# A change to a kernel

A Trainium2 kernel in Tile. Each change is traced through the code before it is run; then its result is given, and at the end why.

## The inputs

From the reference program:

~~~python
D_MODEL = 1024
BATCH = 1
SEQ = 256
DEPTH = 2
CHUNK = 64
CONV_CH = 512
CONV_WIDTH = 3
GLA_HEADS = 4
GLA_DK = 64
GLA_DV = 128
GLA_KW = GLA_HEADS * GLA_DK
GLA_VW = GLA_HEADS * GLA_DV
GATE_RANK = 16
GATE_NORMALIZER = 16.0
GATE_LOG_MIN = -1.0
MIX_WIDTH = CONV_CH + GLA_VW
IN_WIDTH = 3 * CONV_CH + 2 * GLA_KW + 2 * GLA_VW + GATE_RANK
IN_SPLITS = (
    CONV_CH,
    2 * CONV_CH,
    3 * CONV_CH,
    3 * CONV_CH + GLA_KW,
    3 * CONV_CH + 2 * GLA_KW,
    3 * CONV_CH + 2 * GLA_KW + GLA_VW,
    3 * CONV_CH + 2 * GLA_KW + 2 * GLA_VW,
)
D_FF = 2816
N_EXPERTS = 8
TOP_K = 2
D_FF_EXPERT = 2816
N_DENSE = (DEPTH + 1) // 2
N_MOE = DEPTH // 2
DEEPNORM_ALPHA = (2.0 * DEPTH) ** 0.25
DEEPNORM_BETA = (8.0 * DEPTH) ** -0.25
LN_EPS = 1e-5
RMS_EPS = 1e-6
N_A = DEPTH // 2
N_B = DEPTH - N_A
PLE_DIM = 256
FOX_HEADS = 16
FOX_HEAD_DIM = D_MODEL // FOX_HEADS
FOX_IN = 3 * D_MODEL + FOX_HEADS
FOX_GATE_BIAS = 3.0
MLA_HEADS = 16
QK_NOPE_DIM = 128
BLOCK_Q = 128
def setup_inputs(seed=0):
    out = dict(first_inputs(seed))
    for name, value in second_inputs(seed + 1).items():
        if name != "x":
            out[name + "_2"] = value
    return out
def setup_inputs(seed=0):
    import zlib
    import numpy as np
    out = dict(_drawn_inputs(seed))
    spreads = {}
    factors = {'gk_b': 8.0,
     'gla_norm_w': 5.828,
     'ple_b_gate_2': 8.0,
     'fox_b_f_2': 44.576,
     'mla_q_norm_2': 8.0,
     'kv_norm_2': 8.0}
    for name, (base, spread) in spreads.items():
        noise = np.random.default_rng([zlib.crc32(name.encode()), seed]).standard_normal(out[name].shape)
        drawn = base * np.exp(spread * noise) if base else spread * noise
        out[name] = __import__('jax').numpy.asarray(drawn.astype(out[name].dtype))
    for name, factor in factors.items():
        out[name] = (out[name] * factor).astype(out[name].dtype)
    return out
~~~

## The kernel

This version passes the check below. Parts that the changes do not touch are left out, as marked.

~~~python
from collections import deque
from contextlib import ExitStack
import concourse.bass as bass
import concourse.tile as tile
from concourse import mybir
from concourse.masks import make_identity
from concourse._compat import with_exitstack
F32 = mybir.dt.float32
F32R = mybir.dt.float32r
BF16 = mybir.dt.bfloat16
AF = mybir.ActivationFunctionType
ALU = mybir.AluOpType
AX = mybir.AxisListType
PSUM = bass.MemoryType.PSUM
P = 128
D = 1024
S = 256
KB = D // P
DFF = 2816
CW = 256
# ... lines 21 to 65 left out
        self.kern, self.src, self.sizes, self.extra, self.halves, self.raw = kern, src, sizes, extra, [], None
# ... lines 67 to 75 left out
    def __init__(self, kern, t, ps, cols, grow=None, mode="T", r=None):
        self.k, self.t, self.ps, self.cols, self.grow, self.mode = kern, t, ps, cols, grow, mode
# ... lines 78 to 138 left out
class Kern:
# ... lines 140 to 145 left out
        self.rawp = pool("rawp", 4)
        self.wp = pool("wp", 1)
        self.rowp = pool("rowp", 1)
        self.lnp = pool("lnp", 2)
        self.smp = pool("smp", 4)
        self.acp = pool("acp", 2)
        self.pacc = pool("pacc", 4, space=PSUM)
        self.pgu = pool("pgu", 2, space=PSUM)
# ... lines 154 to 166 left out
        self.rate, self.sched, self.at, self.ph = 1, "", 0, ''
        self.mod, self.pend, self.mp, self.known, self.memo = {}, deque(), None, set(), {}
        self.queue, self.ready, self.cur, self.live, self.parts = deque(), deque(), None, 0, 0
    def open_pool(self, name):
        self.mstack = ExitStack()
        self.mp = self.mstack.enter_context(self.tc.tile_pool(name=name, bufs=1))
    def close_pool(self):
        self.mstack.close()
        self.mp = None
    def raw(self, src, f=2048):
        t = self.rawp.tile([P, 2048], F32, tag="raw", name="raw")
# ... lines 178 to 182 left out
        self.sched, self.at, self.ph = TICKS.get(name, ""), 0, name
# ... lines 184 to 256 left out
    def mm3(self, out, xh, xl, yh, yl, first, last):
        mm = self.nc.tensor.matmul
        mm(out, xh, yh, start=first, stop=False)
        mm(out, xh, yl, start=False, stop=False)
        mm(out, xl, yh, start=False, stop=last)
    def split(self, h, l, src):
        self.nc.scalar.copy(h, src)
        self.nc.vector.tensor_tensor(out=l, in0=src, in1=h.bitcast(F32), op=ALU.subtract)
# ... lines 265 to 276 left out
    def to_T(self, t, cols, between=None):
        nc = self.nc
        ts = slice(t * P, t * P + P)
        pts = []
        for hf in range(2):
            pt = self.ptr.tile([P, 512], F32, tag="tr", name="pt")
# ... lines 283 to 286 left out
        for hf in range(2):
            ks = slice(hf * 4, hf * 4 + 4)
# ... lines 289 to 302 left out
    def ada_task(self, layer, vec, q):
        nc = self.nc
        def f():
# ... lines 306 to 309 left out
            def half(i):
                wk = w[:, i * D:(i + 1) * D]
                nc.vector.scalar_tensor_tensor(out=wk, in0=wk, scalar=1.0, in1=self.cond, op0=ALU.mult, op1=ALU.mult,
                                               accum_out=out[:, i:i + 1])
            half(0)
            def rest():
# ... lines 316 to 321 left out
            return rest
# ... lines 323 to 326 left out
    def row_of(self, g, tag):
        nc = self.nc
        row = self.rowp.tile([P, D], F32, tag=tag, name=tag)
        for hf in range(2):
            pt = self.ptr.tile([P, 512], F32, tag="tr", name="pt")
            for i in range(4):
                kb = hf * 4 + i
                nc.tensor.matmul(pt[:, i * P:(i + 1) * P], g[:, kb:kb + 1].to_broadcast([P, P]), self.ident,
                                 start=True, stop=True)
            nc.scalar.copy(row[:, hf * 512:hf * 512 + 512], pt)
# ... lines 337 to 342 left out
    def fold(self, gi, sc, sh, name):
        nc = self.nc
        g, b = self.cols[:, gi:gi + 8], self.cols[:, gi + 8:gi + 16]
        if sc is None:
# ... lines 347 to 353 left out
    def gate_up(self, lh, ll, wg, scale, free, mid=None):
        nc = self.nc
        ps = self.pgu.tile([P, 512], F32, tag="gu", name="gu")
        for kb in range(KB):
# ... lines 358 to 360 left out
            self.mm3(ps, lh(kb), ll(kb), wh[:, sl], wl[:, sl], kb == 0, kb == KB - 1)
# ... lines 362 to 367 left out
        sg = self.acp.tile([P, CW], F32, name="sg")
        nc.scalar.activation(out=sg, in_=ps[:, :CW], func=AF.Silu)
        h = self.acp.tile([P, S + 2], F32, tag="h", name="h")[:, :CW]
        nc.vector.scalar_tensor_tensor(out=h, in0=sg, scalar=scale, in1=ps[:, CW:], op0=ALU.mult, op1=ALU.mult)
        self.tick(self.rate)
        return h
    def gate_up_T(self, wg, i, scale, pool, free, mid=None):
        nc = self.nc
        ps = self.pgu.tile([P, 512], F32, tag="gu", name="gu")
        for kb in range(KB):
            u, hf = wg[kb // 4], (kb % 4) // 2
            wh, wl = u.halves[hf]
            for g in range(2):
                o = (kb % 2) * 512 + g * CW + i * P
                self.mm3(ps[:, g * S:(g + 1) * S], wh[:, o:o + P], wl[:, o:o + P], self.uh[:, kb, :], self.ul[:, kb, :],
# ... lines 383 to 389 left out
        sg = self.acp.tile([P, CW], F32, name="sg")
        nc.scalar.activation(out=sg, in_=ps[:, :S], func=AF.Silu)
        h = self.acp.tile([P, S + 2], F32, tag="h", name="h")[:, :S]
        nc.vector.scalar_tensor_tensor(out=h, in0=sg, scalar=scale, in1=ps[:, S:], op0=ALU.mult, op1=ALU.mult)
        self.tick(2)
        hh = pool.tile([P, S], F32R, name="fh", bufs=6)
        hl = pool.tile([P, S], F32R, name="fl", bufs=6)
        self.split(hh, hl, h)
        return hh, hl
    def turn(self, h):
# ... lines 400 to 402 left out
        hh = self.acp.tile([P, CW], F32R, name="hh")
        hl = self.acp.tile([P, CW], F32R, name="hl")
        self.split(hh, hl, tr[:, :CW])
        return hh, hl
    def down(self, part, wd, acc, first, last, free, norm=None, mid=None, then=None):
# ... lines 408 to 410 left out
        for i, hf in order:
            wh, wl = wd.halves[i]
            hh, hl = part(i)
            sl = slice(hf * 512, hf * 512 + 512)
            self.mm3(acc[hf], hh, hl, wh[:, sl], wl[:, sl], first and i == 0, last and i == 1)
# ... lines 416 to 496 left out
    def proj_tok(self, ps, t, units, kbs=range(KB), free=False, mid=None, width=512):
        ts = slice(t * P, t * P + P)
        for kb in kbs:
# ... lines 500 to 502 left out
            self.mm3(ps[:, :width], self.uh[:, kb, ts], self.ul[:, kb, ts], wh[:, sl], wl[:, sl], kb == 0,
# ... lines 504 to 510 left out
    def proj_T(self, ps, unit, off, m, stride=256, free=False):
        n = KB // len(unit.halves)
        for kb in range(KB):
            wh, wl = unit.halves[kb // n]
            sl = slice((kb % n) * stride + off, (kb % n) * stride + off + m)
            self.mm3(ps, wh[:, sl], wl[:, sl], self.uh[:, kb, :], self.ul[:, kb, :], kb == 0, kb == KB - 1)
# ... lines 517 to 520 left out
    def out_proj(self, units, y, acc, kbs, first, last, free, mid=None, ticks=8):
        for n, kb in enumerate(kbs):
            u, half = units[kb // 2], kb % 2
            for hf in range(2):
# ... lines 525 to 528 left out
                else:
                    (yh, yl), (wh, wl) = y(kb), u.halves[half]
                    self.mm3(acc[hf], yh, yl, wh[:, sl], wl[:, sl], *ends)
# ... lines 532 to 564 left out
    def gla_mixer(self, layer, done, start=None, before_out=None):
        nc, a = self.nc, self.a
        k = {}
        def consts():
# ... lines 569 to 578 left out
            gk2 = k["gk2"] = self.acp.tile([16, S], F32, tag="hh", name="gk2")
            nc.sync.dma_start(out=gk2, in_=a["gk_w2"][layer])
        def evac(t, n, ps):
            if n not in k:
                k[n] = self.lnp.tile([P, 2, 512], F32, tag="r", name="vg")
            if n == 0:
                nc.scalar.copy(k[0][:, t, :], ps)
                return
            sg = k[1]
            nc.scalar.activation(out=sg[:, t, :], in_=ps, func=AF.Silu)
        if start is not None:
# ... lines 590 to 618 left out
                    ps = self.pgu.tile([P, 512], F32, tag="gu", name="gu")
                    self.proj_tok(ps, t, un[2 * n:2 * n + 2], free=t == 1, mid=mid)
                    evac(t, n, ps)
        v, sg = k[0], k[1]
        mp = self.mp
        self.rows(ROW_LN1 + 2 * layer)
        ps = self.pgu.tile([P, 512], F32, tag="gu", name="gu")
        self.proj_T(ps[:16, :S], self.take(), 0, 16, stride=16, free=True)
        glow = self.acp.tile([16, S], F32, tag="hl", name="glow")
        nc.scalar.copy(glow, ps[:16, :S])
# ... lines 629 to 632 left out
        for pr in range(2):
# ... lines 634 to 648 left out
        for pr in range(2):
# ... lines 650 to 660 left out
        for pr in range(2):
# ... lines 662 to 670 left out
        else:
            yh = mp.tile([P, 4, S], F32R, name="yh")
            yl = mp.tile([P, 4, S], F32R, name="yl")
        st, yg = {}, {}
        parts = [lambda: self.gla_turn(kout, st), lambda: self.gla_states(v, e1, st)]
        for t in range(2):
            parts.append(lambda t=t: self.gla_scores(t, q, kin, k["mask"], yg))
            for o in range(2):
                parts.append(lambda t=t, o=o: self.gla_out(t, o, q, v, sg, st, yg))
# ... lines 680 to 682 left out
        for i in range(4):
            for m in range(3):
# ... lines 685 to 687 left out
                ps = self.pgu.tile([P, 512], F32, tag="gu", name="gu")
                self.proj_T(ps[:, :S], u, (n % 2) * P, P, free=n % 2 == 1)
                if m == 0:
                    cc = self.acp.tile([P, S], F32, tag="sg", name="cc")
                    nc.scalar.copy(cc, ps[:, :S])
                elif m == 1:
                    z = self.acp.tile([P, S + 2], F32, tag="h", name="z")
# ... lines 695 to 697 left out
                    zz = self.acp.tile([P, S + 2], F32, tag="h", name="zz")[:, :S]
# ... lines 699 to 703 left out
                else:
                    out = yf[:, i, :] if layer in WHOLE else zz
                    nc.vector.tensor_tensor(out=out, in0=ps[:, :S], in1=zz, op=ALU.mult)
                    if layer not in WHOLE:
                        self.split(yh[:, i, :], yl[:, i, :], zz)
# ... lines 709 to 714 left out
        for t in range(2):
            ts = slice(t * P, t * P + P)
            pt = self.ptr.tile([P, 512], F32, tag="tr", name="pt")
            for h in range(4):
                nc.tensor.transpose(pt[:, h * P:(h + 1) * P], yg[t][:, h * P:(h + 1) * P], self.ident)
            gw = self.cols[:, COL_GNW + layer:COL_GNW + layer + 1]
            yo = pt.rearrange("p (h i) -> p h i", h=4)
# ... lines 722 to 729 left out
        def y(t):
# ... lines 731 to 733 left out
            return lambda kb: ((yh[:, kb, ts], yl[:, kb, ts]) if kb < 4
# ... lines 735 to 771 left out
    def gla_turn(self, kout, st):
        nc = self.nc
        kt = st["kt"] = self.mp.tile([P, 2, 2, P], F32, tag="e2", name="kt")
        for t in range(2):
            pt = self.ptr.tile([P, 512], F32, tag="tr", name="pt")
            for pr in range(2):
                nc.tensor.transpose(pt[:, pr * P:(pr + 1) * P], kout[:, pr, t * P:(t + 1) * P], self.ident)
            nc.scalar.copy(kt[:, t].rearrange("p r d -> p (r d)"), pt[:, :S])
    def gla_states(self, v, eb, st):
        nc, kt = self.nc, st["kt"]
        st["st"] = s = self.mp.tile([P, 3, 2, P], F32, name="state")
        for n in range(3):
            t, o = n // 2, (n % 2) * 64
            pk = self.ptr.tile([P, 512], F32, tag="tr", name="pk")
            for pr in range(2):
                for hh in range(2):
                    h = pr * 2 + hh
                    nc.tensor.matmul(pk[hh * 64:hh * 64 + 64, pr * P:(pr + 1) * P],
                                     kt[o:o + 64, t, pr, hh * 64:hh * 64 + 64],
# ... lines 791 to 799 left out
    def gla_scores(self, t, q, kin, mask, yg):
        nc = self.nc
        ts = slice(t * P, t * P + P)
        yg[t] = self.mp.tile([P, 512], F32, tag=("bc", "e1")[t], name="y")
        scs = yg["s", t] = self.mp.tile([P, 2, 2, P], F32, tag="e3", name="scs")
        for o in (0, 1):
            os = slice(o * 64, o * 64 + 64)
            pscore = self.ptr.tile([P, 512], F32, tag="tr", name="pscore")
            for pr in range(2):
                nc.tensor.matmul(pscore[:, pr * P:(pr + 1) * P], kin[os, pr, ts], q[os, pr, ts],
# ... lines 810 to 812 left out
    def gla_out(self, t, o, q, v, sg, st, yg):
        nc = self.nc
        y, scs, s = yg[t], yg["s", t], st["st"]
        os = slice(o * 64, o * 64 + 64)
        po = self.pacc.tile([P, 512], F32, tag="acc", name="po")
        for pr in range(2):
            h = pr * 2 + o
            ps = slice(pr * P, pr * P + P)
            for n in (2 * t, 2 * t + 1):
# ... lines 822 to 824 left out
                if n > 0:
                    nc.tensor.matmul(po[r:r + 64, ps], q[os, pr, n * 64:n * 64 + 64], s[os, n - 1, pr, :],
                                     start=False, stop=True)
        ms = self.smp.tile([P, 4], F32, name="ms")
        for pr in range(2):
# ... lines 830 to 834 left out
        for pr in range(2):
            h = pr * 2 + o
            hs = slice(h * P, (h + 1) * P)
            nc.vector.scalar_tensor_tensor(out=y[:, hs], in0=sg[:, t, hs], scalar=rs[:, pr:pr + 1],
                                           in1=po[:, pr * P:(pr + 1) * P], op0=ALU.mult, op1=ALU.mult)
    def want_moe(self):
        gu, dn = self.a["moe_gu"], self.a["moe_dn"]
# ... lines 842 to 849 left out
    def moe_consts(self):
# ... lines 851 to 859 left out
        io32 = self.acp.tile([P, P], mybir.dt.int32, tag="sg", name="io32")
# ... lines 861 to 870 left out
        ps = self.ptr.tile([P, 512], F32, tag="tr", name="pr")
# ... lines 872 to 878 left out
    def moe(self, L, rank, sel, gc, bc, grow, done):
# ... lines 880 to 883 left out
        mp = self.mp
        sm = lambda name, shape: mp.tile(shape, F32, name=name)
        self.load_ahead(*[lambda: mp.tile([P, 1024], F32, tag="xs", name="xsr", bufs=5)] * 2,
                        lambda: self.rowp.tile([P, D], F32, tag="G", name="rawg"),
                        lambda: self.rowp.tile([P, D], F32, tag="B", name="rawb"))
        s1, s2, tmp, W, pos = (sm(n, [P, 2, 8]) for n in ("s1", "s2", "tmp", "W", "pos"))
        ps = self.pgu.tile([P, 512], F32, tag="gu", name="gu")
# ... lines 891 to 919 left out
        cuts = self.rowp.tile([P, 2, 2, CW], F32R, tag="cond", name="cuts")
# ... lines 921 to 929 left out
        def turn_choice(pr, So):
            for e in range(2):
                i = 2 * pr + e
                ST[i] = mp.tile([P, S], F32R, tag="ST", name="ST", bufs=3)
                pt = self.ptr.tile([P, 512], F32, tag="tr", name="pt")
                for t in range(2):
                    nc.tensor.transpose(pt[:, t * P:t * P + P], So[:, t, e * P:(e + 1) * P].bitcast(F32), self.ident)
                nc.scalar.copy(ST[i], pt[:, :S])
        def gather(pr, So, part):
            e = 2 * pr
            if part == 0:
                xs[e] = tuple(mp.tile([P, KB, P], F32R, tag="xs", name="xs", bufs=5) for _ in range(2))
                xs[e + 1] = mp.tile([P, KB, P], F32, tag="xs", name="xf", bufs=5)
            uu = self.lnp.tile([P, 2, S], F32, tag="ut", name="uu")
# ... lines 944 to 958 left out
            ks = slice(part * 2, part * 2 + 2)
            h, l = xs[e]
            nc.vector.tensor_copy(h[:, ks, :], uu[:, :, 0:P])
            nc.vector.tensor_tensor(out=l[:, ks, :], in0=uu[:, :, 0:P], in1=h[:, ks, :].bitcast(F32), op=ALU.subtract)
            nc.vector.tensor_copy(xs[e + 1][:, ks, :], uu[:, :, P:])
        def split_second(e):
            f = xs[e]
            h = mp.tile([P, KB, P], F32R, tag="xs", name="xs", bufs=5)
            nc.scalar.copy(h, f)
            l = mp.tile([P, KB, P], F32R, tag="xs", name="xs", bufs=5)
            nc.vector.tensor_tensor(out=l, in0=f, in1=h.bitcast(F32), op=ALU.subtract)
            xs[e] = h, l
        def combine(e, acc):
            st = ST.pop(e)
            y = {}
            def cut(q):
                y[q] = cuts[:, q % 2, 0, :], cuts[:, q % 2, 1, :]
                self.split(*y[q], acc[q // 2][:, (q % 2) * CW:(q % 2) * CW + CW])
            def add(q):
                sl = slice(q * CW, q * CW + CW)
                yh, yl = y.pop(q)
                pc = self.pgu.tile([P, 512], F32, tag="gu", name="comb")
                for t in range(2):
                    ts = slice(t * P, t * P + P)
                    ps = pc[:, t * CW:t * CW + CW]
                    nc.tensor.matmul(ps, st[:, ts], yh, start=True, stop=False)
                    nc.tensor.matmul(ps, st[:, ts], yl, start=False, stop=True)
# ... lines 986 to 998 left out
        def base(t):
            rh = end["h", t] = mp.tile([P, D], F32R, tag="xs", name="rh", bufs=5)
            rl = end["l", t] = (cuts.rearrange("p a b c -> p (a b c)") if t else
                                mp.tile([P, D], F32R, tag="xs", name="rl", bufs=5))
            self.split(rh, rl, racc[t])
        def slot_weights(e):
# ... lines 1005 to 1011 left out
            nc.scalar.copy(end["i"], self.ident)
        def sums():
# ... lines 1014 to 1020 left out
            for n in ("h", "l"):
                end[n] = mp.tile([P, D], F32R, tag="xs", name="y" + n, bufs=5)
        def share(acc, hf):
            sl = slice(hf * 512, hf * 512 + 512)
            f = self.lnp.tile([P, 4, P], F32, tag="ut", name="yf").rearrange("p a b -> p (a b)")
            nc.vector.scalar_tensor_tensor(out=f, in0=acc[hf], scalar=end["w"][:, 0:1],
                                           in1=grow()[:, sl], op0=ALU.mult, op1=ALU.mult)
            self.split(end["h"][:, sl], end["l"][:, sl], f)
# ... lines 1029 to 1052 left out
        racc = [self.lnp.tile([P, D], F32, tag="r", name="racc") for _ in range(2)]
# ... lines 1054 to 1058 left out
        for i in range(n + 1):
# ... lines 1060 to 1106 left out
            if i:
# ... lines 1108 to 1112 left out
                if j == NCH - 1 and e < NE - 1:
                    cut, add = combine(e, acc.pop(e))
                    for q in range(5):
                        todo.append((cut, add, q))
# ... lines 1117 to 1121 left out
    def overflow(self, mp, cmi, gc, bc, W, pos, racc, ov):
# ... lines 1123 to 1127 left out
        ut = mp.tile([P, KB, P], F32, tag="xs", name="uto", bufs=5)
        wov = [mp.tile([P, D], F32, tag="xs", name="wov", bufs=5) for _ in range(2)]
        ps = self.pgu.tile([P, 512], F32, tag="gu", name="gu")
        acc = self.acc2()
        tr = self.ptr.tile([P, 512], F32, tag="tr", name="trh")
        sg = self.acp.tile([P, CW], F32, name="sg")
        h = self.acp.tile([P, S + 2], F32, tag="h", name="h")[:, :CW]
        hT = self.acp.tile([P, CW], F32, tag="hh", name="hT")
# ... lines 1136 to 1138 left out
        def tile(t):
            ts = slice(t * P, t * P + P)
            xn = wov[0]
            nc.vector.tensor_tensor(out=xn.rearrange("p (k i) -> p k i", k=KB), in0=self.uh[:, :, ts].bitcast(F32),
                                    in1=self.ul[:, :, ts].bitcast(F32), op=ALU.add)
            for kb in range(KB):
                nc.tensor.transpose(tr[:, :P], xn[:, kb * P:(kb + 1) * P], self.ident)
                nc.scalar.activation(out=ut[:, kb, :], in_=tr[:, :P], func=AF.Identity,
                                     scale=gc[:, kb:kb + 1], bias=bc[:, kb:kb + 1])
            with tc.For_i(0, 8, 1) as e:
                for j in range(NCH):
                    for kq in range(4):
                        g = load(wov[kq % 2], a["moe_gu"][bass.ds(e, 1), j, kq // 2], (kq % 2) * 1024)
                        for kb in (2 * kq, 2 * kq + 1):
                            nc.tensor.matmul(ps, ut[:, kb, :], g[:, (kb % 2) * 512:(kb % 2) * 512 + 512],
                                             start=kb == 0, stop=kb == KB - 1)
                    d = [load(wov[i], a["moe_dn"][bass.ds(e, 1), j], i * 1024) for i in range(2)]
                    nc.scalar.activation(out=sg, in_=ps[:, :CW], func=AF.Silu)
                    nc.vector.tensor_tensor(out=h, in0=ps[:, CW:], in1=sg, op=ALU.mult)
                    for i in range(2):
                        nc.tensor.transpose(tr[:, i * P:(i + 1) * P], h[:, i * P:(i + 1) * P], self.ident)
                    nc.scalar.copy(hT, tr[:, :CW])
                    for i in range(2):
                        for hf in range(2):
                            nc.tensor.matmul(acc[hf], hT[:, i * P:(i + 1) * P], d[i][:, hf * 512:hf * 512 + 512],
                                             start=j == 0 and i == 0, stop=j == NCH - 1 and i == 1)
                for hf in range(2):
                    sl = slice(hf * 512, hf * 512 + 512)
                    nc.vector.scalar_tensor_tensor(out=racc[t][:, sl], in0=acc[hf], scalar=ov[:, t, 0:1],
                                                   in1=racc[t][:, sl], op0=ALU.mult, op1=ALU.add)
                nc.vector.tensor_copy(nx[:, 0:7], ov[:, t, 1:8])
                nc.vector.tensor_copy(ov[:, t, 0:7], nx[:, 0:7])
# ... lines 1171 to 1173 left out
    def att_consts(self):
        nc, cp = self.nc, self.cp
        mb = self.acp.tile([P, P], F32, tag="sg", name="maskf")
# ... lines 1177 to 1179 left out
        self.maskb = cp.tile([P, P], BF16, name="maskb")
        nc.gpsimd.tensor_copy(self.maskb, mb)
        self.identb = cp.tile([P, P], BF16, name="identb")
        nc.gpsimd.tensor_copy(self.identb, self.ident)
        self.identr = cp.tile([16, 16], F32R, name="identr")
        nc.scalar.copy(self.identr, self.ident[:16, :16])
    def softmax(self, Sx, cum, scale):
        nc = self.nc
        m = self.smp.tile([P, 2], F32, name="m")
        nb = self.smp.tile([P, 2], F32, name="nb")
        sm = self.smp.tile([P, 2], F32, name="sm")
        sl = (slice(0, P), slice(P, 3 * P))
        for t in range(2):
            nc.vector.reduce_max(out=m[:, t:t + 1], in_=Sx[:, sl[t]], axis=AX.X)
        if cum is None:
            nc.vector.tensor_scalar(out=nb, in0=m, scalar1=-scale, scalar2=None, op0=ALU.mult)
# ... lines 1196 to 1202 stand in the diff
        nc.vector.reciprocal(sm, sm)
        for t in range(2):
# ... lines 1205 to 1216 stand in the diff
        mm = self.nc.tensor.matmul
        mm(out[:, 0:P], v(0), pT[:, 0:P], start=True, stop=True)
        mm(out[:, P:2 * P], v(0), pT[:, P:2 * P], start=True, stop=False)
        mm(out[:, P:2 * P], v(1), pT[:, 2 * P:3 * P], start=False, stop=True)
    def want_fox(self):
        w = self.a["fox_in"]
# ... lines 1223 to 1229 left out
    def fox(self, done, row):
# ... lines 1231 to 1233 left out
        def values(t, hf):
# ... lines 1235 to 1239 left out
            ps = self.pgu.tile([P, 512], F32, tag="gu", name="gu")
            self.proj_tok(ps, t, uv[2 * hf:2 * hf + 2], free=t == 1, mid=mid)
            if t not in v:
                v[t] = self.lnp.tile([P, D], F32, tag="r", name="v")
            nc.scalar.copy(v[t][:, hf * 512:hf * 512 + 512], ps)
# ... lines 1245 to 1247 left out
        mp = self.mp
        self.rows(row)
        ps = self.pgu.tile([P, 512], F32, tag="gu", name="gu")
        values(1, 1)
        self.proj_T(ps[:16, :S], self.take(), 0, 16, stride=16, free=True)
        f = self.acp.tile([16, S], F32, tag="hh", name="f")
        e = self.acp.tile([16, S], F32, tag="hl", name="e")
# ... lines 1255 to 1260 left out
        one = self.acp.tile([16, S], F32, tag="hl", name="one")
        nc.gpsimd.memset(one, 1.0)
        cum = self.acp.tile([16, S], F32, tag="hh", name="cum")
        nc.vector.tensor_tensor_scan(out=cum, data0=one, data1=f, initial=0.0, op0=ALU.mult, op1=ALU.add)
        nq = mp.tile([16, 3 * P], F32, tag="prob", bufs=2, name="nq")
        nc.vector.tensor_scalar(out=nq[:, 0:P], in0=cum[:, 0:P], scalar1=-1.0, scalar2=None, op0=ALU.mult)
        nc.vector.tensor_scalar(out=nq[:, P:3 * P], in0=cum, scalar1=-1.0, scalar2=None, op0=ALU.mult)
        nqh = mp.tile([16, 3 * P], F32R, name="nqh")
        nql = mp.tile([16, 3 * P], F32R, name="nql")
        self.split(nqh, nql, nq)
        cumt = mp.tile([P, 2, 16], F32, name="cumt")
        yh = mp.tile([P, 8, S], F32R, name="yh")
        yl = mp.tile([P, 8, S], F32R, name="yl")
        def turn_cum():
            pt = self.ptr.tile([P, 512], F32, tag="tr", name="pt")
            for t in range(2):
                nc.tensor.transpose(pt[:, t * 16:t * 16 + 16], cum[:, t * P:(t + 1) * P], self.ident[:16, :16])
            nc.vector.tensor_copy(cumt.rearrange("p t h -> p (t h)"), pt[:, :32])
        def proj(pr):
            u = self.take()
            q = self.acp.tile([P, S], F32, tag="sg", name="q")
            k = self.acp.tile([P, S + 2], F32, tag="h", name="k")[:, :S]
            ps = self.pgu.tile([P, 512], F32, tag="gu", name="gu")
# ... lines 1284 to 1286 left out
            ps = self.pgu.tile([P, 512], F32, tag="gu", name="gu")
            self.proj_T(ps[:, :S], u, P, P, free=True)
            nc.scalar.copy(k, ps[:, :S])
            self.tick()
            return q, k
        def scores(pr, q, k, between):
            ps = []
            for o in range(2):
                if o:
                    between()
                h = 2 * pr + o
                os = slice(o * 64, o * 64 + 64)
                Sx = self.pacc.tile([P, 512], F32, tag="acc", name="score")
                lb = self.identr[:, h:h + 1].to_broadcast([16, P])
                mm = nc.tensor.matmul
                mm(Sx[:, 0:3 * P], lb, nqh, start=True, stop=False)
                mm(Sx[:, 0:3 * P], lb, nql, start=False, stop=False)
                mm(Sx[:, 0:P], q[os, 0:P], k[os, 0:P], start=False, stop=False)
                mm(Sx[:, P:3 * P], q[os, P:S], k[os, :], start=False, stop=False)
                mm(Sx[:, 0:P], self.identb, self.maskb, start=False, stop=False)
                mm(Sx[:, 2 * P:3 * P], self.identb, self.maskb, start=False, stop=True)
                ps.append(self.softmax(Sx, cumt[:, :, h], 1.0))
            return ps
        def value(pr, pTs):
            po = self.pgu.tile([P, 512], F32, tag="gu", name="gu")
# ... lines 1312 to 1314 left out
            self.split(yh[:, pr, :], yl[:, pr, :], po[:, :S])
        def y(t):
            ts = slice(t * P, t * P + P)
            return lambda kb: (yh[:, kb, ts], yl[:, kb, ts])
        qk, pTs = proj(0), None
        turn_cum()
        for pr in range(8):
            ps = scores(pr, *qk, lambda: pTs and value(pr - 1, pTs))
# ... lines 1323 to 1329 left out
            pTs = [self.prob_T(p) for p in ps]
# ... lines 1331 to 1334 left out
    def rms_T(self, src, n, gcol, h, l, t):
        nc = self.nc
        cn = self.lnp.tile([P, 4, P], F32, tag="ut", name="cn").rearrange("p a b -> p (a b)")
# ... lines 1338 to 1342 left out
        def rest():
            pt = self.ptr.tile([P, 512], F32, tag="tr", name="pt")
            nb = n // P
            ts = slice(t * P, t * P + P)
            for i in range(nb):
                nc.tensor.transpose(pt[:, i * P:(i + 1) * P], cn[:, i * P:(i + 1) * P], self.ident)
            cf = self.lnp.tile([P, 4, P], F32, tag="ut", name="cf")[:, :nb, :]
            for i in range(nb):
                nc.scalar.activation(out=cf[:, i, :], in_=pt[:, i * P:(i + 1) * P], func=AF.Identity,
                                     scale=self.cols[:, gcol + i:gcol + i + 1])
            nc.vector.tensor_copy(h[:, :, ts], cf)
            nc.vector.tensor_tensor(out=l[:, :, ts], in0=cf, in1=h[:, :, ts].bitcast(F32), op=ALU.subtract)
        return rest
    def want_kv(self):
        for k in range(2):
            self.want(self.a["kv_dn"][k], (640, 640))
    def shared_kv(self, t):
        nc, a = self.nc, self.a
# ... lines 1361 to 1369 stand in the diff
        ts = slice(t * P, t * P + P)
        ps = self.pgu.tile([P, 512], F32, tag="gu", name="gu")
        self.proj_tok(ps, t, self.ukv, free=t == 1, width=320)
        kr = self.acp.tile([P, 2, 64], F32, tag="hh", name="kr")
        t1 = self.acp.tile([P, 64], F32, tag="hl", name="t1")
        c, s = cs[:, 0:32], cs[:, 32:64]
        x1, x2 = ps[:, 256:288], ps[:, 288:320]
        tt = nc.vector.tensor_tensor
        tt(out=t1[:, 0:32], in0=x2, in1=s, op=ALU.mult)
        tt(out=t1[:, 32:64], in0=x1, in1=s, op=ALU.mult)
        tt(out=kr[:, 0, 0:32], in0=x1, in1=c, op=ALU.mult)
        tt(out=kr[:, 0, 32:64], in0=x2, in1=c, op=ALU.mult)
        tt(out=kr[:, 0, 0:32], in0=kr[:, 0, 0:32], in1=t1[:, 0:32], op=ALU.subtract)
        tt(out=kr[:, 0, 32:64], in0=kr[:, 0, 32:64], in1=t1[:, 32:64], op=ALU.add)
        nc.vector.tensor_copy(kr[:, 1, :], kr[:, 0, :])
        fin = self.rms_T(ps[:, :256], 256, COL_KVN, self.ckh, self.ckl, t)
# ... lines 1386 to 1392 stand in the diff
        a = self.a
        for k in range(2):
            self.want(a["mla_dq"][k], (768, 768))
        for g in range(10):
            if g > 1:
                self.want(a["mla_o"][g - 2])
            if g < 8:
                self.want(a["kv_up"][g], (1024,))
                self.want(a["mla_uq"][g], (768, 384))
    def mla(self, done, row):
        nc, tc, a = self.nc, self.tc, self.a
        scale = 192.0 ** -0.5
        c = {}
        def opened():
# ... lines 1407 to 1413 stand in the diff
            e = self.smp.tile([P, 4], F32, name="m")
            nc.scalar.activation(out=e, in_=self.neghalf, func=AF.Exp)
            c["cqh"] = mp.tile([P, 3, S], F32R, name="cqh")
            c["cql"] = mp.tile([P, 3, S], F32R, name="cql")
        ud = self.take(2)
        def down_q(t, mid=None):
            ps = self.pgu.tile([P, 512], F32, tag="gu", name="gu")
            self.proj_tok(ps, t, ud, free=t == 1, width=384, mid=mid)
            return self.rms_T(ps[:, :384], 384, COL_QN, c["cqh"], c["cql"], t)
        def val(kv):
            v = self.mp.tile([P, 2, 2 * P], F32, name="v", bufs=2)
            kvh, kvl = kv.halves[0]
            ps = self.pgu.tile([P, 512], F32, tag="gu", name="gu")
            for t in range(2):
                ts = slice(t * P, t * P + P)
                for kb in range(2):
                    sl = slice(kb * 512 + 256, kb * 512 + 512)
                    self.mm3(ps[:, t * S:(t + 1) * S], self.ckh[:, kb, ts], self.ckl[:, kb, ts], kvh[:, sl],
                             kvl[:, sl], kb == 0, kb == 1)
            nc.scalar.copy(v.rearrange("p t d -> p (t d)"), ps)
            return v
        def keys(kv):
            wh, wl = kv.halves[0]
            ps = self.pgu.tile([P, 512], F32, tag="gu", name="gu")
            for h in range(2):
                for kb in range(2):
# ... lines 1440 to 1449 stand in the diff
                sl = slice((kb % 2) * 384 + o, (kb % 2) * 384 + o + m)
                self.mm3(ps, wh[:, sl], wl[:, sl], c["cqh"][:, kb, :], c["cql"][:, kb, :], kb == 0, kb == 2)
# ... lines 1452 to 1490 stand in the diff
            h = z % 2
# ... lines 1492 to 1498 stand in the diff
        uo, acc = {}, {}
        def out(z, t, free):
            if z // 2 not in uo:
                uo[z // 2] = self.take()
            if t not in acc:
                acc[t] = self.acc2()
            wh, wl = uo[z // 2].halves[z % 2]
            yh, yl = ys[z]
            ts = slice(t * P, t * P + P)
            for hf in range(2):
                sl = slice(hf * 512, hf * 512 + 512)
                self.mm3(acc[t][hf], yh[:, ts], yl[:, ts], wh[:, sl], wl[:, sl], z == 0, z == 15)
# ... lines 1511 to 1514 left out
        v, qr, qn, kn, us = {0: val(kv)}, {}, {}, {}, {0: uq}
        self.tick(0)
        self.nxt()
        kn[0] = keys(kv)
# ... lines 1519 to 1525 left out
        f1()
        kn[1] = keys(kv)
        self.tick(0)
        qr[0], rest = rope(uq)
        qn[0] = queries(uq)
        rest()
# ... lines 1532 to 1538 stand in the diff
            self.tick(0)
            if z > 1:
                out(z - 2, 0, False)
            self.tick()
            if h == 0 and g < 7:
                if g + 1 not in us:
                    kv, us[g + 1] = self.take(2)
                qr[g + 1], rest = rope(us[g + 1])
            if h == 1 and g < 7:
                qn[g + 1] = queries(us[g + 1])
            self.tick(0)
            if 1 < z < hold + 2:
                out(z - 2, 1, True)
            self.tick()
            if h == 0 and g < 7:
                rest()
                if g + 1 not in v:
                    v[g + 1] = val(kv)
# ... lines 1557 to 1563 stand in the diff
        out(15, 0, False)
        n0 = done(0, acc[0])
        n0.stats()
        n0.scale_all()
        for z in range(hold + 1, 16):
            out(z, 1, True)
            self.tick()
# ... lines 1571 to 1581 left out
    def ple(self, i, done, row):
        nc, a = self.nc, self.a
        c = {}
        def opened():
# ... lines 1586 to 1588 left out
            pT = mp.tile([P, 2 * S], F32, name="pT")
            nc.sync.dma_start(out=pT, in_=a["ple_p"][i])
            ph = c["ph"] = mp.tile([P, 2 * S], F32R, name="ph")
            pl = c["pl"] = mp.tile([P, 2 * S], F32R, name="pl")
            self.split(ph, pl, pT)
        ug = self.take(4)
        d = {}
        def gate(t, hf, mid=None):
            ps = self.pgu.tile([P, 512], F32, tag="gu", name="gu")
            self.proj_tok(ps, t, ug[2 * hf:2 * hf + 2], free=t == 1, mid=mid)
            sl = slice(hf * 512, hf * 512 + 512)
            if t not in d:
                d[t] = self.mp.tile([P, D], F32, tag="delta", name="delta", bufs=2)
            nc.vector.tensor_tensor(out=d[t][:, sl], in0=ps, in1=self.pleb[:, sl], op=ALU.add)
            nc.scalar.activation(out=d[t][:, sl], in_=d[t][:, sl], func=AF.Sigmoid)
        def emb(t, hf):
            sl = slice(hf * 512, hf * 512 + 512)
            ps = self.pacc.tile([P, 512], F32, tag="acc", name="pp")
            for kb in range(2):
                wh, wl = c["up"].halves[kb]
                ks = slice(kb * S + t * P, kb * S + t * P + P)
                self.mm3(ps, c["ph"][:, ks], c["pl"][:, ks], wh[:, sl], wl[:, sl], kb == 0, kb == 1)
# ... lines 1611 to 1637 left out
    def load_ahead(self, *tiles):
# ... lines 1639 to 1641 left out
        for i, u in enumerate(units[-len(tiles) // 2:]):
            u.raw = []
            for m in range(2):
                t = tiles[2 * i + m]()
                self.nc.sync.dma_start(out=t, in_=u.src[:, m * 1024:m * 1024 + 1024])
                u.raw.append(t)
    def plan_first(self):
# ... lines 1649 to 1656 left out
        for u, n in zip(units, (1,) * 8 + (2, 2) + (0,) * 3 + (1, 0) * 16 + (0,) + (1,) * 11 + (0,) * 6):
            self.queue.append(u)
# ... lines 1659 to 1661 left out
            LOG.setdefault("q", []).append(n)
            for _ in range(min(n, len(tasks))):
                self.queue.append(tasks.popleft())
# ... lines 1665 to 1678 left out
    def first(self):
# ... lines 1680 to 1682 left out
        self.cond = self.row_of(self.condc, "cond")
# ... lines 1684 to 1692 left out
        for t in range(2):
            z = self.lnp.tile([P, KB, P], F32, tag="r", name="xT")
            for hf in range(2):
                pt = self.ptr.tile([P, 512], F32, tag="tr", name="pt")
                for i in range(4):
                    kb = hf * 4 + i
                    nc.tensor.transpose(pt[:, i * P:(i + 1) * P], x[:, t, kb * P:(kb + 1) * P], self.ident)
                nc.scalar.copy(z[:, hf * 4:hf * 4 + 4, :].rearrange("p k t -> p (k t)"), pt)
            xT.append(z)
        self.moe_consts()
        self.att_consts()
        def modulate(q, t):
            sc, sh = self.mod[0, 1], self.mod[0, 0]
            ks = slice(2 * q, 2 * q + 2)
            ut = xT[t][:, ks, :]
# ... lines 1708 to 1711 left out
            self.split(self.uh[:, ks, ts], self.ul[:, ks, ts], ut)
# ... lines 1713 to 1736 left out
        class Norm1(Norm):
            def logits(self, hf):
                k = self.k
                if hf == 0:
                    self.lg = k.pgu.tile([P, 512], F32, tag="gu", name="lg")
                pt = k.ptr.tile([P, 512], F32, tag="tr", name="pt")
                ut = k.lnp.tile([P, 4, P], F32, tag="ut", name="ut")
                for i in range(4):
                    kb = hf * 4 + i
                    nc.tensor.transpose(pt[:, i * P:(i + 1) * P], self.r[:, kb * P:(kb + 1) * P], k.ident)
                nc.scalar.copy(ut.rearrange("p i t -> p (i t)"), pt)
# ... lines 1748 to 1750 left out
            def settle(self):
# ... lines 1752 to 1759 left out
                gt = k.acp.tile([P, 8, 8], F32, tag="sg", name="gt")
                eq = k.acp.tile([P, 8, 8], F32, tag="sg", name="eq")
# ... lines 1762 to 1778 left out
            def scales(self):
                ts = slice(self.t * P, self.t * P + P)
                for hf in range(2):
                    sl = slice(hf * 512, hf * 512 + 512)
                    self.scale(sl)
                    nc.scalar.copy(self.k.uh[:, hf * 4:hf * 4 + 4, ts],
                                   self.r[:, sl].rearrange("p (k i) -> p k i", k=4))
            def low(self):
                k, ts = self.k, slice(self.t * P, self.t * P + P)
                for hf in range(2):
                    ks = slice(hf * 4, hf * 4 + 4)
                    nc.vector.tensor_tensor(out=k.ul[:, ks, ts],
                                            in0=self.r[:, hf * 512:hf * 512 + 512].rearrange("p (k i) -> p k i", k=4),
                                            in1=k.uh[:, ks, ts].bitcast(F32), op=ALU.subtract)
# ... lines 1793 to 1809 left out
    def second(self, layers=range(2)):
# ... lines 1811 to 1814 left out
        for l in layers:
            n = 4 * l + 5
            i = 4 * l
            rest = {}
            if l == 1:
                self.nxt()
                rest[0] = self.shared_kv(0)
            def early(i):
                rest[i - 1]()
                if i == 1:
                    rest[1] = self.shared_kv(1)
# ... lines 1826 to 1834 left out
            def hook(j):
                if j == 3:
                    self.rows(ROW_LNB + 2 * (i + 2))
                if j == 4:
                    self.pleb = self.rowp.tile([P, D], F32, tag="grow", name="pleb")
# ... lines 1840 to 1859 left out
def _layout(inputs):
# ... lines 1861 to 1877 left out
    c.append(np.pad(g("fox_b_f_2")[0], (0, P - 16))[:, None])
# ... lines 1879 to 1889 left out
    r.append(np.pad(g("gla_norm_w").reshape(-1), (0, D - 256)))
    r.append(g("c")[0])
# ... lines 1892 to 1909 left out
    for l in range(2):
        w = wi[l]
        cb, cc, ch, q, k, v, gg, lo = np.split(w, [512, 1024, 1536, 1792, 2048, 2560, 3072], axis=1)
# ... lines 1913 to 1915 left out
        us.append(np.concatenate([rhs(vg) if l else rows2(vg), lhs(q), lhs(k), lhs(conv)]))
        low.append(lo.reshape(8, P, 16).transpose(1, 0, 2).reshape(P, 128))
# ... lines 1918 to 1952 left out
    A["rope_T"] = np.stack([np.concatenate([cos.T] * 4), np.concatenate([-sin.T, sin.T] * 2)])
# ... lines 1954 to 1969 left out
~~~

## The check

Each version is built for the chip and then run in the instruction-level simulator with its race detector on. The run must end, and the outputs must be finite and agree with the reference within bounds. A version can fail by a data race, a semaphore race, a deadlock, NaN or inf, wrong values, a read of memory that it has not written, or a refusal by the build. The simulator fills memory that was never written with NaN and refuses most reads of bytes that still belong to an earlier tile. Tile gives a tile its slot at its first write; tiles of one tag take their slots in the order in which the code first writes them, while other ready work may be reordered; a deadlock over slots is found when the kernel is built.

## Change 1, to the kernel above

~~~diff
--- before.py
+++ after.py
@@ -1196,7 +1196,7 @@
         else:
             nc.vector.tensor_tensor(out=m, in0=m, in1=cum, op=ALU.add)
             nc.vector.tensor_tensor(out=nb, in0=cum, in1=m, op=ALU.subtract)
-        pr = self.mp.tile([P, 3 * P], F32, name="prob", bufs=2)
+        pr = self.mp.tile([P, 3 * P], F32, name="prob", bufs=2 if cum is not None else 1)
         for t in range(2):
             nc.scalar.activation(out=pr[:, sl[t]], in_=Sx[:, sl[t]], func=AF.Exp, scale=scale, bias=nb[:, t:t + 1],
                                  accum_out=sm[:, t:t + 1])
@@ -1205,12 +1205,12 @@
             nc.vector.tensor_scalar(out=pr[:, sl[t]], in0=pr[:, sl[t]], scalar1=sm[:, t:t + 1], scalar2=None,
                                     op0=ALU.mult)
         return pr
-    def prob_T(self, pr):
+    def prob_T(self, pr, bufs=2):
         nc = self.nc
         pt = self.ptr.tile([P, 512], F32, tag="tr", name="ptp")
         for i in range(3):
             nc.tensor.transpose(pt[:, i * P:(i + 1) * P], pr[:, i * P:(i + 1) * P], self.ident)
-        pT = self.mp.tile([P, 3 * P], F32, name="pT", bufs=2)
+        pT = self.mp.tile([P, 3 * P], F32, name="pT", bufs=bufs)
         nc.scalar.copy(pT, pt[:, :3 * P])
         return pT
     def pv(self, out, v, pT):
@@ -1361,9 +1361,8 @@
         if t == 0:
             ck = self.rowp.tile([P, 2, 2, S], F32R, tag="grow", name="ck")
             self.ckh, self.ckl = ck[:, 0], ck[:, 1]
-            kr = self.rowp.tile([P, 3, S], F32, tag="cond", name="krope")
-            self.krT, self.cosT, self.sinT = kr[:, 0, :], kr[:, 1, :], kr[:, 2, :]
-            nc.sync.dma_start(out=kr[:, 1:3, :], in_=a["rope_T"].rearrange("a p s -> p a s"))
+            krT = self.rowp.tile([P, 2, S], F32R, tag="cond", name="krT")
+            self.krh, self.krl = krT[:, 0], krT[:, 1]
             self.ukv = self.take(2)
         cs = self.acp.tile([P, 64], F32, tag="sg", name="cs")
         nc.sync.dma_start(out=cs, in_=a["rope_tok"][:, t, :])
@@ -1386,7 +1385,7 @@
         def rest():
             pt = self.ptr.tile([P, 512], F32, tag="tr", name="pt")
             nc.tensor.transpose(pt[:, :P], kr.rearrange("p a r -> p (a r)"), self.ident)
-            nc.scalar.copy(self.krT[:, ts], pt[:, :P])
+            self.split(self.krh[:, ts], self.krl[:, ts], pt[:, :P])
             fin()
         return rest
     def want_mla(self):
@@ -1407,7 +1406,10 @@
             self.nxt()
             self.open_pool("mla")
             mp = self.mp
-            perm = c["perm"] = mp.tile([P, P], F32, name="perm")
+            kr = self.lnp.tile([P, 2 * S + P], F32, tag="r", name="krope")
+            self.cosT, self.sinT = kr[:, 0:S], kr[:, S:2 * S]
+            nc.sync.dma_start(out=kr[:, :2 * S].rearrange("p (a s) -> p a s", a=2), in_=a["rope_T"].rearrange("a p s -> p a s"))
+            perm = c["perm"] = kr[:, 2 * S:]
             for b in range(4):
                 s = b ^ 1
                 nc.gpsimd.tensor_copy(perm[:, b * 32:b * 32 + 32], self.ident[:, s * 32:s * 32 + 32])
@@ -1440,10 +1442,11 @@
                     sl = slice(kb * 512 + h * P, kb * 512 + h * P + P)
                     self.mm3(ps[:, h * S:(h + 1) * S], wh[:, sl], wl[:, sl], self.ckh[:, kb, :], self.ckl[:, kb, :],
                              kb == 0, kb == 1)
-            kn = self.mp.tile([P, 2, S], F32, name="kn", bufs=2)
-            nc.scalar.copy(kn.rearrange("p h s -> p (h s)"), ps)
+            kh = self.mp.tile([P, 2, S], F32R, name="kh", bufs=2)
+            kl = self.mp.tile([P, 2, S], F32R, name="kl", bufs=2)
+            self.split(kh.rearrange("p h s -> p (h s)"), kl.rearrange("p h s -> p (h s)"), ps)
             kv.free_all()
-            return kn
+            return kh, kl
         def up_q(ps, uq, o, m):
             for kb in range(3):
                 wh, wl = uq.halves[kb // 2]
@@ -1452,39 +1455,39 @@
         def rope(uq):
             ps = self.pgu.tile([P, 512], F32, tag="gu", name="gu")
             up_q(ps[:, :S], uq, 256, P)
+            qh, ql = (self.mp.tile([P, S], F32R, name=n, bufs=2) for n in ("qrh", "qrl"))
             xr = self.acp.tile([P, S], F32, tag="hh", name="xr")
             nc.scalar.copy(xr, ps[:, :S])
-            qr = self.mp.tile([P, S], F32, name="qr", bufs=2)
+            qr = self.acp.tile([P, S], F32, tag="hl", name="qr")
             nc.vector.tensor_tensor(out=qr, in0=ps[:, :S], in1=self.cosT, op=ALU.mult)
             def rest():
                 pr = self.pgu.tile([P, 512], F32, tag="gu", name="pr")
                 nc.tensor.matmul(pr[:, :S], c["perm"], xr, start=True, stop=True)
-                x2 = self.acp.tile([P, S], F32, tag="hl", name="x2")
+                x2 = self.acp.tile([P, S], F32, tag="hh", name="x2")
                 nc.vector.tensor_tensor(out=x2, in0=pr[:, :S], in1=self.sinT, op=ALU.mult)
                 nc.vector.tensor_tensor(out=qr, in0=qr, in1=x2, op=ALU.add)
-            return qr, rest
+                self.split(qh, ql, qr)
+            return (qh, ql), rest
         def queries(uq):
             ps = self.pgu.tile([P, 512], F32, tag="gu", name="gu")
             qn = []
             for h in range(2):
                 up_q(ps[:, h * S:(h + 1) * S], uq, h * P, P)
             for h in range(2):
-                q = self.acp.tile([P, S], F32, tag="sg", name="qn")
-                nc.scalar.copy(q, ps[:, h * S:(h + 1) * S])
-                qn.append(q)
+                qh = self.acp.tile([P, S], F32R, tag="sg", name="qnh")
+                ql = self.acp.tile([P, S + 2], F32R, tag="h", name="qnl")[:, :S]
+                self.split(qh, ql, ps[:, h * S:(h + 1) * S])
+                qn.append((qh, ql))
             uq.free_all()
             return qn
         def scores(qr, h, qn, kn):
             Sx = self.ptr.tile([P, 512], F32, tag="tr", name="score")
             os = slice(h * 64, h * 64 + 64)
-            rq = qr[os, :]
             mm = nc.tensor.matmul
-            mm(Sx[:, 0:P], qn[:, 0:P], kn[:, 0:P], start=True, stop=False)
-            mm(Sx[:, 0:P], rq[:, 0:P], self.krT[os, 0:P], start=False, stop=False)
-            mm(Sx[:, 0:P], self.identb, self.maskb, start=False, stop=True)
-            mm(Sx[:, P:3 * P], qn[:, P:S], kn, start=True, stop=False)
-            mm(Sx[:, P:3 * P], rq[:, P:S], self.krT[os, :], start=False, stop=False)
-            mm(Sx[:, 2 * P:3 * P], self.identb, self.maskb, start=False, stop=True)
+            for o, ts, ks in ((slice(0, P), slice(0, P), slice(0, P)), (slice(P, 3 * P), slice(P, S), slice(0, S))):
+                self.mm3(Sx[:, o], qn[0][:, ts], qn[1][:, ts], kn[0][:, h, ks], kn[1][:, h, ks], True, False)
+                self.mm3(Sx[:, o], qr[0][os, ts], qr[1][os, ts], self.krh[os, ks], self.krl[os, ks], False, False)
+                mm(Sx[:, o.stop - P:o.stop], self.identb, self.maskb, start=False, stop=True)
             return self.softmax(Sx, None, scale)
         ys = {}
         def value(z, v, pT):
@@ -1492,7 +1495,7 @@
             po = self.pgu.tile([P, 512], F32, tag="gu", name="gu")
             self.pv(po[:, :S], lambda kt: v[:, kt, h * P:(h + 1) * P], pT)
             if z < 8:
-                ys[z] = (self.mp.tile([P, S], F32R, name="yh", bufs=3), self.mp.tile([P, S], F32R, name="yl", bufs=3))
+                ys[z] = (self.mp.tile([P, S], F32R, name="yh", bufs=2), self.mp.tile([P, S], F32R, name="yl", bufs=2))
             else:
                 ys[z] = self.uh[:, z - 8, :], self.ul[:, z - 8, :]
             self.split(*ys[z], po[:, :S])
@@ -1532,7 +1535,7 @@
         hold = 10
         for z in range(16):
             g, h = z // 2, z % 2
-            pr = scores(qr[g], h, qn[g][h], kn[g][:, h, :])
+            pr = scores(qr[g], h, qn[g][h], kn[g])
             self.tick()
             if z > 0:
                 value(z - 1, v[(z - 1) // 2], pT)
@@ -1557,7 +1560,7 @@
             if h == 1 and g < 7 and g + 1 not in kn:
                 kn[g + 1] = keys(kv)
             self.tick(0)
-            pT = self.prob_T(pr)
+            pT = self.prob_T(pr, 1)
         out(14, 0, False)
         value(15, v[7], pT)
         out(hold, 1, True)
~~~

### Trace

1. The hunks, in order.
- `softmax`: `prob` has two slots when `cum` is given, one otherwise.
- `prob_T`: new argument `bufs`, so `pT` may have one slot.
- `shared_kv`: the `cond` row becomes `krT` [P,2,256] F32R; the rope table load leaves.
- its `rest`: `split` into `krh`, `krl`.
- `opened`: `krope` [P,640] F32 in `lnp` tag `r` holds cos, sin and `perm`.
- `keys`: `kh`, `kl`, two slots each.
- `rope`: new `qrh`, `qrl`; `qr` moves to tag `hl`, `x2` to `hh`.
- `queries`: pairs on tags `sg` and `h`.
- `scores`: two rounds of `mm3` plus a mask.
- `value`: `yh`, `yl` go from three slots to two.
- call sites: `kn[g]` whole, `prob_T(pr, 1)`.

2. Does one `prob` slot block? In trip z, `scores` writes `prob` and `pT = self.prob_T(pr, 1)` at the end of the same trip transposes it. Trip z+1 writes `prob` only after that read in program order. At z=0, z=7 and z=15 one tile is live. Fox passes a `cum`, so its count stays 2, equal to that of `nq` on tag `prob`.

3. One `pT` slot: trip 0 writes pT(0). Trip 1 runs `value(z - 1, v[(z - 1) // 2], pT)`, whose matmuls read it, before the `prob_T` that ends trip 1. The copy then waits only on matmuls already issued. The last pT is read by `value(15, v[7], pT)` with nothing written after. No cycle arises.

4. Two `yh` slots against the delayed output projection: trip z writes ys[z-1], then `out(z - 2, 0, False)` and, while z < 12, `out(z - 2, 1, True)` read ys[z-2]. Trip 3 writes ys[2] into the slot of ys[0], whose two readers were in trip 2. Trip 8 writes ys[7] over ys[5], read in trip 7. From ys[8] on the bytes are in `uh` and `ul`. The reads after the loop, `out(hold, 1, True)` and z from 11, concern only indices of 10 and above. Two slots suffice.

5. The `kh`, `kl` slots: `kn[0]` and `kn[1]` fill both. The next `keys(kv)` stands under `if h == 1 and g < 7 and g + 1 not in kn`, so at g=1, z=3 it writes kn[2] over kn[0], last read at z=1. At g=6, z=13 kn[7] replaces kn[5], last read at z=11. `ps` is a full [P,512] bank; `split` has ScalarE read it, and VectorE's subtraction needs `h`, so the two reads are ordered by data.

6. `rope`: `qh, ql` are taken by `tile()` early but first written by `self.split(qh, ql, qr)` in `rest`. At z=0, `rope` for g=1 runs and `rest()` closes the same trip; the second slot is free. At z=2, qr[2] replaces qr[0], last read at z=1. Scores of z=3 still use qr[1], in the other slot. `xr` then `x2` use both `hh` slots. The `perm` matmul has read `xr` before `x2` exists, and the next `xr` takes the slot of a consumed one. `qr` on `hl` dies in `rest`.

7. Could `kr` and `t1` of `shared_kv`, also on `hh` and `hl`, collide with this? `keys` reads `ckh` for all 256 tokens, and `fin()` in `rest` writes `ckh` right after the `kr` transpose. Both `rest` calls therefore come before `kn[0] = keys(kv)`, and the first `rope` comes later. The `hh` slots are released before `xr`.

8. `queries`: `qnh` uses `sg` and `qnl` uses `h`, two slots each, two tiles per pair. qn[g+1] is written when h == 1, after `scores` of that trip; both old heads have been read by then. `qnl` is cut to `[:, :S]`, so the shapes agree. `split` into a F32R slice is the form already used for `uh`.

9. `scores`: the first round covers columns 0:128 with queries and keys 0:128, the second columns 128:384 with queries 128:256 and keys 0:256. `mm3(..., True, False)` starts the group, the rope `mm3` continues, and the mask lands on 0:128 and 256:384 with `stop=True`. The Trainium skill's PSUM page says `first_mm` clears the has-written bits of the whole bank; the second round's start does that, but the first group has already ended and its data stay. All N are at most 256, and one bank holds 1536 bytes per partition of 2048.

10. The rope operands are `qr[0][os, ts]` and `krh[os, ks]`, both on partitions 0-63 or both on 64-127. `kr` was doubled by `nc.vector.tensor_copy(kr[:, 1, :], kr[:, 0, :])`, so the transposed 128 rows hold the key twice. Neighbouring matmuls use all rows, which include this half, and all the matmuls come from one engine. F32R operands are written as F32R by `split`. The dropped product is low times low, as elsewhere; precision is not lost noticeably.

11. `krope`: does each byte have a writer before its reader? The DMA fills 0:512 from [2,128,256], and four `tensor_copy` calls of 32 columns fill 512:640. `cosT`, `sinT` and `perm` are read in `rope`, after `opened`. `krT[:, 0]` for both halves comes from the two `rest` calls. Printed code reads `cosT` nowhere else.

12. Is slot `r` a deadlock? The tag has two slots of 4096 bytes, and `krope` needs 2560. It is last read by the rope of g=7, at z=12, before `done(0, acc[0])`, so a later tile on `r` waits on finished work. Where `opened` is called, and whether an earlier `Norm` still owns both slots then, is left out. In fox, `v[t]` takes both `r` slots during its projections, a comparable moment, though that alone does not settle it. The sync queue issues this load, so a late release would also hold back what follows on it. Nothing printed closes a cycle.

13. Space in the `mla` pool, per partition: perm -512, keys +4096, rope +2048, prob -1536, pT -1536, yh and yl -2048, net +512 bytes. The printed tiles sum to 29 KiB; `moe` has 20 KiB in `xs` alone, 3 KiB in `ST`, and more left out. The `cond` and `r` tags keep their larger tiles. The limit cannot be formed from the printed lines.

14. Weighing: every cut slot has its last reader ahead of the next writer, and every new operand has a writer. The riskiest access is the `krope` tile on tag `r`; its last read precedes `done(0, acc[0])`, while its start rests on unseen lines. A slot deadlock or a refusal for 512 bytes remains possible. The forecast is a pass.

Verdict before the run: it passes the check (chance of passing: 79 in 100).

### Result

The version passed the check. It also gave the right result on a Trainium2 chip.

## Why change 1 passed

A near version deadlocked:

~~~text
DeadlockException: Deadlock detected!
Tile raw_20340 (needed by I-20341, InstDMACopy from kernel.py::178) is waiting for a slot of tag 'raw' (without tag= or offset=, a tile's tag is its name) of pool 'rawp' (bufs=4); all of that tag's slots are held by raw_20059, raw_20239, raw_20256, raw_20262.
Tile kh_20138 (needed by I-20140, InstTensorCopy from kernel.py::263) is waiting for a slot of tag 'kh' (without tag= or offset=, a tile's tag is its name) of pool 'mla' (bufs=1); all of that tag's slots are held by kh_20028.
[cut]
~~~

From that version to this one:

~~~diff
--- before.py
+++ after.py
@@ -1407,8 +1407,8 @@
             self.open_pool("mla")
             mp = self.mp
-            kr = self.lnp.tile([P, 2, S], F32, tag="r", name="krope")
-            self.cosT, self.sinT = kr[:, 0, :], kr[:, 1, :]
-            nc.sync.dma_start(out=kr, in_=a["rope_T"].rearrange("a p s -> p a s"))
-            perm = c["perm"] = mp.tile([P, P], F32, name="perm")
+            kr = self.lnp.tile([P, 2 * S + P], F32, tag="r", name="krope")
+            self.cosT, self.sinT = kr[:, 0:S], kr[:, S:2 * S]
+            nc.sync.dma_start(out=kr[:, :2 * S].rearrange("p (a s) -> p a s", a=2), in_=a["rope_T"].rearrange("a p s -> p a s"))
+            perm = c["perm"] = kr[:, 2 * S:]
             for b in range(4):
                 s = b ^ 1
@@ -1443,6 +1443,6 @@
                     self.mm3(ps[:, h * S:(h + 1) * S], wh[:, sl], wl[:, sl], self.ckh[:, kb, :], self.ckl[:, kb, :],
                              kb == 0, kb == 1)
-            kh = self.mp.tile([P, 2, S], F32R, name="kh")
-            kl = self.mp.tile([P, 2, S], F32R, name="kl")
+            kh = self.mp.tile([P, 2, S], F32R, name="kh", bufs=2)
+            kl = self.mp.tile([P, 2, S], F32R, name="kl", bufs=2)
             self.split(kh.rearrange("p h s -> p (h s)"), kl.rearrange("p h s -> p (h s)"), ps)
             kv.free_all()
@@ -1496,5 +1496,5 @@
             self.pv(po[:, :S], lambda kt: v[:, kt, h * P:(h + 1) * P], pT)
             if z < 8:
-                ys[z] = (self.mp.tile([P, S], F32R, name="yh", bufs=3), self.mp.tile([P, S], F32R, name="yl", bufs=3))
+                ys[z] = (self.mp.tile([P, S], F32R, name="yh", bufs=2), self.mp.tile([P, S], F32R, name="yl", bufs=2))
             else:
                 ys[z] = self.uh[:, z - 8, :], self.ul[:, z - 8, :]
~~~

The place most likely to break is the pair of key tiles. Before the loop the code calls `kn[0] = keys(kv)` and then `kn[1] = keys(kv)`. Only afterwards come `qr[0], rest = rope(uq)` and `qn[0] = queries(uq)`, and the first reader of `kn[0]` is `scores` at z=0, which needs both results. So two key pairs are alive at once. In this version `name="kh", bufs=2` and the same on `kl` give each its own slot; the passing kernel before it had `kn` with `bufs=2`.

The near version has no `bufs` on either tile, so pool `mla` (bufs=1) gives one. Its message names the pair: `kh_20138` waits for the slot held by `kh_20028`. That slot is freed only by the `scores` of heads 0 and 1, which the code places after the second `keys`. The waiting copy (I-20140) keeps the second `keys` from finishing; likely the work of `rope` and `queries`, which `scores` needs, is held up behind it, though the printed part of the message does not show by what. Likely too, `raw_20340` waits because the copies that read the held `raw` tiles are held up behind that waiting copy. The deciding rule comes from the code and the message: a tag needs as many slots as tiles written before the oldest one's last read, where that read needs the waiting write or work held up behind it. In the loop two suffice: kn[2] at z=3 replaces kn[0], last read at z=1.

The trace in hindsight. The forecast was right. Step 5 decided it: `kn[0]` and `kn[1]` fill both slots, kn[2] at z=3 follows kn[0]'s last read at z=1, and kn[7] at z=13 follows kn[5]'s at z=11. Recounting gives the same net +512 bytes and 29 KiB in step 13, and the reader trips of steps 4, 6 and 8 hold. Step 12 rested on left-out lines for when `krope` gets its `r` slot, step 7 on where the second `rest` call stands, and step 13 could not form the limit; the pass settles that the slots are got, the order holds and the pool fits.

To carry over. When a tile is split into two, or its `bufs` is changed, count the tiles of the tag that are written before the first one's last reader, calls ahead of the loop included. Here two `keys` calls precede any `scores`, so one slot deadlocks and two pass.
